# A change to a kernel

A Trainium2 kernel in raw Bass. Each change is traced through the code before it is run; then its result is given, and at the end why.

## The inputs

From the reference program:

~~~python
D_MODEL = 2048
BATCH = 1
SEQ = 256
DEPTH = 2
CHUNK = 64
N_EVEN = (DEPTH + 1) // 2
N_ODD = DEPTH // 2
DN_ALPHA = (2 * DEPTH) ** 0.25
DN_BETA = (8 * DEPTH) ** -0.25
LN_EPS = 1e-5
A_WIDTH = D_MODEL // 2
A_HEAD = 64
A_HEADS = A_WIDTH // A_HEAD
A_DECAY_LORA = 64
A_ICL_LORA = 64
A_GATE_LORA = 160
A_SIZES = (A_WIDTH, A_WIDTH, A_WIDTH, A_DECAY_LORA, A_ICL_LORA, A_GATE_LORA)
A_COLS = sum(A_SIZES)
A_GN_EPS = 64e-5
B_WIDTH = D_MODEL // 2
B_BLOCKS = 16
B_BLOCK = B_WIDTH // B_BLOCKS
B_CONV = 4
B_C = 8.0
B_COLS = 2 * B_WIDTH
EVEN_COLS = A_COLS + B_COLS
C_HEADS = 16
C_HEAD_DIM = 128
C_Q_RANK = 512
C_KV_RANK = 256
IDX_HEADS = 16
IDX_DIM = 64
TOPK_MAX = 256
Q_BLOCK = 128
ODD_SIZES = (C_Q_RANK, C_KV_RANK, IDX_DIM, IDX_HEADS)
ODD_COLS = sum(ODD_SIZES)
REL_BUCKETS = 32
REL_MAX_DIST = 128
D_FF = 5632
FFN_CONV = 3
PLE_DIM = 256
HEAD_DIM = 128
BLOCK = 128
WINDOW = 128
RMS_EPS = 1e-6
NEG_INF = -1e30
SWA_HEADS = 8
SWA_KV_HEADS = 2
MLA_HEADS = 4
MLA_V_DIM = 128
def setup_inputs(seed=0):
    out = dict(first_inputs(seed))
    for name, value in second_inputs(seed + 1).items():
        if name != "x":
            out[name + "_2"] = value
    return out
def setup_inputs(seed=0):
    import zlib
    import numpy as np
    out = dict(_drawn_inputs(seed))
    spreads = {}
    factors = {'rel_bias': 3.522,
     'ffn_conv_b': 5.077,
     'a_w2': 8.0,
     'a_a0': 6.912,
     'a_k_k': 8.0,
     'a_k_a': 8.0,
     'a_gn_g': 8.0,
     'a_gn_b': 8.0,
     'b_conv_b': 3.688,
     'b_b_r': 8.0,
     'b_b_i': 8.0,
     'c_q_norm': 8.0,
     'c_kv_norm': 8.0,
     'c_kidx_g': 8.0,
     'c_kidx_b': 8.0,
     'norm_g_2': 4.74,
     'swa_sink_2': 8.0,
     'mla_q_norm_2': 8.0,
     'mla_kv_norm_2': 8.0,
     'diff_subln_2': 8.0,
     'final_norm_2': 2.863}
    for name, (base, spread) in spreads.items():
        noise = np.random.default_rng([zlib.crc32(name.encode()), seed]).standard_normal(out[name].shape)
        drawn = base * np.exp(spread * noise) if base else spread * noise
        out[name] = __import__('jax').numpy.asarray(drawn.astype(out[name].dtype))
    for name, factor in factors.items():
        out[name] = (out[name] * factor).astype(out[name].dtype)
    return out
~~~

## The kernel

This version passes the check below. Parts that the changes do not touch are left out, as marked.

~~~python
from contextlib import ExitStack
import numpy as np
import concourse.bass as bass
from concourse import mybir
T = 256
P = 128
D = 2048
DT = D // P
DFF = 5632
FT = DFF // P
DEPTH = 2
ALPHA = float((2 * DEPTH) ** 0.25)
AT = 8
C = 64
SPL = 19456
# ... lines 16 to 20 left out
SCR = 2 * (HHW + FC * 2 * P) - 2 * T
PI_BELOW = 3.1415925
# ... lines 23 to 41 left out
VCOL, NVEC = columns(VECS)
# ... lines 43 to 52 left out
UNITS = {"ev_in": (22, 1), "ev_out": (8, 1), "up0": (FT, 1), "down0": (8, 4), "pp0": (8, 0), "pg0": (8, 1),
# ... lines 54 to 57 left out
SPLIT = ["ev_in", "ev_out", "up0", "down0", "pg0", "od_in", "od_out", "up1", "down1", "pg1",
# ... lines 59 to 61 left out
    def add(name, n=1):
# ... lines 63 to 73 left out
    for tt in range(2):
        add(f"kbt{tt}", 4)
        for half in range(2):
# ... lines 77 to 128 left out
def build(nc, dram, out, stop=99):
# ... lines 130 to 132 left out
    AX = mybir.AxisListType
    ds = bass.ds
    JOB = mixer_jobs()
# ... lines 136 to 139 left out
    for name, n, _ in WEIGHTS:
        PIECE0[name], UNIT0[name], STEP0[name] = g, u, s
        if name in UNITS:
            units, per = UNITS[name]
# ... lines 144 to 152 left out
        else:
            last = {"bd": ("bd", 7), "lora": ("lg", 3), "uv": ("V", 15)}[name]
# ... lines 155 to 157 left out
    with ctx:
        def sb(name, words):
            return ctx.enter_context(nc.sbuf_tensor(name, [P, words], F))
# ... lines 161 to 167 left out
        posr = sb("posr", T)
        posc = sb("posc", 2)
        posi = ctx.enter_context(nc.sbuf_tensor("posi", [P, T + 2], mybir.dt.int32))
        small = sb("small", 128)
        pc = sb("pc", 8 * 4)
        FR = mybir.dt.float32r
        arena = nc.sbuf_base + (-nc.sbuf_base) % 32
        sb("arena", 2 * DT * T + SCR + 2 * T)
        X = DT * T
        def named(name, at_, width, dt=F):
            return nc.alloc_sbuf_tensor_at(name, [P, width], dt, offset=arena + 4 * at_)
        xa, xb, scr = named("xa", 0, X), named("xb", X, X), named("scr", 2 * X, SCR)
        xa_r, xb_r = named("xa_r", 0, X, FR), named("xb_r", X, X, FR)
        scr_r, spl_r = named("scr_r", 2 * X, SPL, FR), named("spl_r", 2 * X + SPL, 8192, FR)
# ... lines 182 to 189 left out
        def v(name, i=0, n=1):
            return vec[:, VCOL[name] + i:VCOL[name] + i + n]
# ... lines 192 to 208 left out
        S = {n: ctx.enter_context(nc.semaphore(n)) for n in names}
# ... lines 210 to 274 left out
        RL = scr[:, 22016:24064].rearrange("p (b h t) -> p b h t", b=4, h=2)
        PB = scr[:, 24064:25216].rearrange("p (b t) -> p b t", b=3)
        PT = scr[:, 25216:25984].rearrange("p (b t) -> p b t", b=2)
        OL = scr[:, 25984:27008].rearrange("p (b r t) -> p b r t", b=2, r=2)
        CT = tiles(27008, 2)
        WT = scr[:, 27520:27552].rearrange("p (q j) -> p q j", q=2)
        BV = scr[:, 24064:24448]
        HH = tiles(0, FT)
        GU = scr[:, 11264:11264 + 3 * 512].rearrange("p (b x t) -> p b x t", b=3, x=2)
        PP = tiles(0, 16)
        PIN = tiles(16896, 2)
        SG = scr[:, 4096:4096 + 1536].rearrange("p (b x) -> p b x", b=3)
        PR = tiles(0, 46)
        QM = tiles(11776, 6)
        KV = tiles(13312, 8)
        VT = scr[:, 15360:17920].rearrange("p (a s c) -> p a s c", a=10, s=2)
        DIST = tiles(17920, 2)
        DISTS = tiles(18432, 2)
        RC, RS = vec[:, VCOL["cw0"]:VCOL["cw0"] + T], vec[:, VCOL["cw0"] + T:VCOL["cw0"] + 2 * T]
        Y2 = PR[:, 30:46]
        SQ2 = tiles(19456, 16)
        P2 = scr[:, 23552:25088].rearrange("p (b q t) -> p b q t", b=3, q=2)
        PT2 = scr[:, 25088:26112].rearrange("p (b s t) -> p b s t", b=2, s=2)
        OD = tiles(26112, 4)
# ... lines 299 to 304 stand in the diff
                     for h in range(2)] for o in (0, 2048))
        DHI, DLO = ([dsp_r[:, FC * P * (2 * h + o):FC * P * (2 * h + o + 1)].rearrange("p (k n) -> p k n", n=P)
                     for h in range(2)] for o in range(2))
        HHI = scr_r[:, 0:HHW].rearrange("p (a t) -> p a t", t=T)
# ... lines 309 to 313 left out
        def low_part(c):
            return HLO[:, low_slot(HCUT[c]):low_slot(HCUT[c]) + HCUT[c + 1] - HCUT[c], :]
# ... lines 316 to 321 stand in the diff
            return tensor[:, at_:at_ + DT * T].rearrange("p (a t) -> p a t", t=T)
        RHS = {"ev_in": (xav, rtiles(scr_r, 8960), rtiles(scr_r, 13056)),
               "ev_out": (YT, rtiles(scr_r, 8960), rtiles(scr_r, 0)),
               "up0": (xav, rtiles(scr_r, 12800), rtiles(xb_r, 0)),
               "pg0": (xav, rtiles(scr_r, 8192), rtiles(scr_r, 12288)),
               "od_in": (xbv, rtiles(scr_r, 6144), rtiles(scr_r, 10240)),
               "od_out": (QQ, rtiles(scr_r, 6144), rtiles(scr_r, 10240)),
               "up1": (xbv, rtiles(scr_r, 12800), rtiles(xa_r, 0)),
# ... lines 330 to 336 stand in the diff
            def constants():
                sp.dma_start(vec[:, :], dram["vec"]).then_inc(S["in_vec"], 16)
                sp.dma_start(mat[:, :], dram["mat"]).then_inc(S["in_mat"], 16)
                sp.dma_start(relb[0:32, :], dram["relb"]).then_inc(S["in_mat"], 16)
                sp.dma_start(posi[:, :], dram["posi"]).then_inc(S["in_mat"], 16)
            def embedding(l):
                sp.wait_ge(S["g_done"], STEP0[f"pp{l}"])
                sp.dma_start(PIN, dram["p"][l]).then_inc(S["in_p"], 16)
            def load(name, k):
                g = PIECE0[name] + k
                words = dram[name].shape[2]
                if g >= R3:
                    sem, value = piece_done[g - R3]
                    sp.wait_ge(S[sem], value)
                sp.dma_start(slot_of(g)[:, 0:words], dram[name][k]).then_inc(w_ready[g % R3], 16)
            def stream(name, n, before=None):
# ... lines 353 to 362 left out
                with sp.Fori(0, q) as i:
                    for k in range(R3):
                        g = PIECE0[name] + R3 + k
                        sem, value = piece_done[g - R3]
                        sp.wait_ge(S[sem], i * (R3 * (2 if name in SPLIT else 1)) + value)
# ... lines 368 to 380 left out
            if stop < 2:
                sp.wait_ge(S["x_ready"], 1)
                sp.dma_start(out, xa[:, :]).then_inc(S["out_done"], 16)
                sp.wait_ge(S["out_done"], 16)
                return
            ffn(0)
            if stop < 4:
                sp.wait_ge(S["x_ready"], 3)
                sp.dma_start(out, xb[:, :]).then_inc(S["out_done"], 16)
                sp.wait_ge(S["out_done"], 16)
                return
            stream("od_in", 4)
            sp.wait_ge(S["bv_w"], 1)
            sp.dma_start(dram["bias_scratch"], BV[0:16, :]).then_inc(S["bias_out"], 16)
            sp.wait_ge(S["bias_out"], 16)
            skewed = bass.AP(dram["bias_scratch"].tensor, dram["bias_scratch"].offset, [[1, P], [384, 16], [1, T]])
            sp.dma_start(BR, skewed).then_inc(S["in_bias"], 16)
# ... lines 398 to 403 left out
            if stop < 5:
                sp.wait_ge(S["x_ready"], 4)
                sp.dma_start(out, xb[:, :]).then_inc(S["out_done"], 16)
                sp.wait_ge(S["out_done"], 16)
                return
            ffn(1)
            if stop < 6:
                sp.wait_ge(S["x_ready"], 6)
                sp.dma_start(out, xa[:, :]).then_inc(S["out_done"], 16)
                sp.wait_ge(S["out_done"], 16)
                return
            for l in range(2):
                stream(f"in2{l}", 23)
                load(f"muq{l}", 0)
                load(f"mukv{l}", 0)
                stream(f"out2{l}", 8)
            sp.wait_ge(S["h_ready"], 3)
            sp.dma_start(out, xb[:, :]).then_inc(S["out_done"], 16)
            sp.wait_ge(S["out_done"], 16)
        @block.tensor
        def _(pe):
            mm = nc.tensor.matmul
# ... lines 426 to 444 stand in the diff
                            one = mm(out_, WLO[half][:, kk, :], rhi[:, kk, :], start=False, stop=kk == DT - 1)
                        one.then_inc(S["g_done"], 1)
# ... lines 447 to 451 left out
            def down(name):
                g0, u0, l = PIECE0[name], UNIT0[name], int(name[4])
                def unit(k, i):
                    u = u0 + k
                    pe.wait_ge(bank_free[u % R3], i * 2 + (2 * (u // R3) + 2))
                    for piece in range(4):
                        pe.wait_ge(S["hh_hi"], 6 * l + H_SPLIT[piece])
                        for half in range(2):
                            out_ = unit_bank(u)[:, half * T:(half + 1) * T]
                            ready = at(HALF0[name] + 2 * piece + half + 1, k, i, 8)
                            first, last = not (piece or half), piece == 3
                            pe.wait_ge(S["w_hi"], ready)
                            for kk in range(FC):
                                mm(out_, DHI[half][:, kk, :], HHI[:, piece * FC + kk, :],
                                   start=first and kk == 0, stop=False, skip_group_check=True)
                            for kk in range(FC):
                                mm(out_, DHI[half][:, kk, :], HLO[:, low_slot(piece * FC + kk), :],
# ... lines 469 to 493 left out
            def done(one):
                one.then_inc(S["mb_done"], 1)
# ... lines 496 to 575 left out
            for tt in range(2):
# ... lines 577 to 634 left out
                for c in (2 * tt, 2 * tt + 1):
# ... lines 636 to 672 left out
                    if c < 3:
                        b = open_job((f"s{c}", 0))
                        for h in range(16):
                            rows = slice(64 * (h % 2), 64 * (h % 2) + 64)
                            o = b[rows, (h // 2) * 64:(h // 2 + 1) * 64]
                            cols = slice(64 * h, 64 * h + 64)
# ... lines 679 to 800 left out
            for l in range(2):
# ... lines 802 to 837 left out
                for t in range(20 + 3):
# ... lines 839 to 864 left out
                    if 0 <= e < 20 and (e < 12 or e % 2):
# ... lines 866 to 871 left out
                        b = open_job((f"O{l}", e))
# ... lines 873 to 877 left out
                product(f"out2{l}")
            rms(2)
        @block.scalar
        def _(act):
            A = nc.scalar.activation
# ... lines 883 to 903 stand in the diff
                        last = SPLIT[SPLIT.index(name) - 1]
                        mixed = halves_of(last)[2] != kt
                        act.wait_ge(S["g_done"], STEP0[last] + HALF0[name] - HALF0[last] - (0 if mixed else 1 - half))
                        act.wait_ge(S["w_lo"], HALF0[name] - (0 if mixed else 1 - half))
                    A(high[half], w[:, :, half * P:(half + 1) * P], ACT.Copy).then_inc(S["w_hi"], 1)
# ... lines 909 to 914 left out
            def down(l):
# ... lines 916 to 918 left out
                for piece, parts in enumerate(((2,), (3, 4), (5,), ())):
                    split(name, piece, 0, 4)
# ... lines 921 to 924 left out
                def unit(k, i):
                    for piece in range(4):
                        split(name, 4 * (k + 1) + piece, i, 4)
                rounds(act, 7, unit)
            def walk(name, n, unit, k0=0):
                def body(k, i):
                    if not (isinstance(i, int) and k0 + k + 1 >= UNITS[name][0]):
                        split(name, k0 + k + 1, i)
                    unit(k0 + k, i)
                if k0 + n == UNITS[name][0]:
                    rounds(act, n - 1, body)
                    body(n - 1, 0)
                else:
                    rounds(act, n, body)
            def job_wait(key):
                j = JOB[key]
                act.wait_ge(S["mb_done"], j + 1)
# ... lines 942 to 985 left out
            A(spl[:, 0:8], spl[:, 0:8], ACT.Exp, scale=-1.0).then_inc(S["lam_e"], 1)
# ... lines 987 to 997 left out
            for i in range(8):
                A(KZ[:, i, :], ZK[:, i, :], ACT.Copy, scale=v("kk", i)).then_inc(S["kk_r"], 1)
                A(GG[:, i, :], ZK[:, i, :], ACT.Square, scale=v("kk", i)).then_inc(S["kk_sq"], 1)
# ... lines 1001 to 1021 left out
            A(AA[:, :, :], T1[:, :, :], ACT.Exp).then_inc(S["rg_exp"], 1)
# ... lines 1023 to 1045 left out
            for k in range(4):
                b = job_wait(("vt", k))
                A(scr[:, 13056 + 512 * k:13056 + 512 * (k + 1)], b[:, :], ACT.Copy).then_inc(S["v_tok"], 1)
            for n in range(3):
                act.wait_ge(S["cum_l"], n + 1)
                src = (T2, KM, KM)[n]
                A(T2[:, :, :], src[:, :, :], ACT.Exp, scale=(1.0, 1.0, -1.0)[n]).then_inc(S["cum_e"], 1)
# ... lines 1053 to 1057 left out
            for tt in range(2):
                for k in range(4):
# ... lines 1060 to 1062 left out
                    A(scr[:, 512 * k:512 * (k + 1)], b[:, :], ACT.Copy).then_inc(job_free(JOB[(f"kbt{tt}", k)]), 1)
# ... lines 1064 to 1071 left out
                for c in (2 * tt, 2 * tt + 1):
                    ch = slice(64 * (c % 2), 64 * (c % 2) + 64)
# ... lines 1074 to 1076 left out
                        if part == 0:
                            act.wait_ge(S["saq"], c + 1)
                        A(SAQ[ch, 512 * part:512 * (part + 1)], b[ch, :], ACT.Copy).then_inc(job_free(JOB[key]), 1)
# ... lines 1080 to 1087 stand in the diff
            if stop < 2:
                return
            ffn(0, xav)
# ... lines 1091 to 1093 left out
            split("od_in", 0, 0)
            rhs("od_in")
            walk("od_in", 4, lambda k, i: None)
# ... lines 1097 to 1103 left out
            for k in range(16):
                u = UNIT0["uk"] + k
                act.wait_ge(S["g_done"], STEP0["uk"] + k + 1)
                A(QA[:, k, :, :].rearrange("p r t -> p (r t)"), unit_bank(u)[:, :], ACT.Copy, scale=float(128 ** -0.5))\
# ... lines 1108 to 1120 left out
            for t in range(16 + 3):
                if t < 16:
                    act.wait_ge(S["at_max"], t + 1)
                    for qt in range(2):
                        ns = P * (qt + 1)
                        seg = PB[:, t % 3, P * qt:P * qt + ns]
                        A(seg, seg, ACT.Exp, bias=small[:, 2 + qt + 8 * (t % 3):3 + qt + 8 * (t % 3)],
                          accum_out=small[:, 4 + qt + 8 * (t % 3):5 + qt + 8 * (t % 3)]).then_inc(S["at_exp"], 1)
                if 0 <= t - 3 < 16:
                    h = t - 3
                    b = job_wait(("O", h))
                    if h >= 2:
                        act.wait_ge(S["mb_done"], JOB[("V", h - 2)] + 1)
                    A(OL[:, h % 2, :, :].rearrange("p r t -> p (r t)"), b[:, :], ACT.Copy)\
                        .then_inc(job_free(JOB[("O", h)]), 1)
            split("od_out", 0, 0)
            act.wait_ge(S["yc_done"], 1)
            rhs("od_out")
            walk("od_out", 8, lambda k, i: None)
            split("up1", 0, 0)
            layer_norm(2, xav)
            if stop < 5:
                return
# ... lines 1144 to 1154 stand in the diff
                    A(SQ2[:, 4 * part:4 * part + 4, :], xav[:, 4 * part:4 * part + 4, :], ACT.Square)\
                        .then_inc(S["h_sq"], 1)
                act.wait_ge(S["h_var"], n + 1)
                A(rstd[:, 0:T], rstd[:, 0:T], ACT.Sqrt).then_inc(S["h_std"], 1)
            for l in range(2):
# ... lines 1160 to 1168 stand in the diff
                    u = UNIT0[name] + 15 + k
                    if k >= R3:
                        act.wait_ge(S["g2_act"], 8 * l + k - R3 + 1)
                    A(G2[:, k % R3, :], unit_bank(u)[:, :], ACT.Sigmoid).then_inc(bank_free[u % R3], 1)
                for k in range(15, 23):
                    walk(name, 1, gate2, k)
# ... lines 1175 to 1183 left out
                for t in range(20):
# ... lines 1185 to 1189 left out
                    for q in range(2):
                        A(P2[:, t % 3, q, :], src[:, q, :], ACT.Exp, bias=small[:, b3 + 2 + q:b3 + 3 + q],
                          scale=float(sc), accum_out=small[:, b3 + 4 + q:b3 + 5 + q]).then_inc(S["t_exp"], 1)
# ... lines 1193 to 1207 stand in the diff
        def _(ve):
            V = nc.vector
            chain = [0]
            def link(ins):
                chain[0] += 1
                ins.then_inc(S["dve"], 1)
                ve.wait_ge(S["dve"], chain[0])
            def linked(ins, sem, value):
                ins.then_inc(sem, 1)
                ve.wait_ge(sem, value)
            def tt(out, a, b, op):
                return V.tensor_tensor(out, a, b, op)
            def ts(out, a, s1, s2=None, op0=ALU.mult, op1=ALU.bypass):
                return V.tensor_scalar(out, a, s1, s2, op0, op1) if s2 is not None else V.tensor_scalar(out, a, s1, None, op0)
            def stt(out, a, s, b, op0=ALU.mult, op1=ALU.add):
                return V.scalar_tensor_tensor(out=out, in0=a, scalar=s, in1=b, op0=op0, op1=op1)
            def unit_wait(name, k, i):
                ve.wait_ge(S["g_done"], at(STEP0[name] + steps_of(name), k, i, steps_of(name)))
# ... lines 1226 to 1240 stand in the diff
                        .then_inc(S["w_lo"], 1)
            def walk(name, n, unit, k0=0):
                def body(k, i):
                    if not (isinstance(i, int) and k0 + k + 1 >= UNITS[name][0]):
                        split(name, k0 + k + 1, i)
                    unit(k0 + k, i)
                if k0 + n == UNITS[name][0]:
                    rounds(ve, n - 1, body)
                    body(n - 1, 0)
                else:
                    rounds(ve, n, body)
            def job_wait(key):
                j = JOB[key]
                ve.wait_ge(S["mb_done"], j + 1)
# ... lines 1255 to 1260 left out
            split("ev_in", 0, 0)
            ve.wait_ge(S["in_vec"], 16)
            ve.wait_ge(S["in_mat"], 48)
            link(ts(omm[:, :], v("mu", 0, 27), -1.0, 1.0, ALU.mult, ALU.add))
# ... lines 1265 to 1267 left out
            stt(spl[:, 0:8], v("lam", 0, 8), -1.0, v("lam", 0, 8), ALU.mult, ALU.max).then_inc(S["setup"], 1)
# ... lines 1269 to 1334 left out
            ts(LD[:, :, :], LD[:, :, :], 1.3e-35, None, ALU.max).then_inc(S["rg_a2"], 1)
# ... lines 1336 to 1352 left out
            tt(T2[:, :, :], KM[:, :, :], LD[:, :, :], ALU.subtract).then_inc(S["cum_l"], 1)
# ... lines 1354 to 1382 left out
            def group_norm_mean(n):
                for k in range(2):
                    b = job_wait((f"gnm{n}", k))
                    if k == 0:
                        ve.wait_ge(S["mb_done"], JOB[(f"gnm{n}", 1)] + 1)
# ... lines 1388 to 1416 left out
            for th in range(2):
                tok = slice(th * P, (th + 1) * P)
                for half in range(2):
                    for g in range(2):
                        for x in range(4):
# ... lines 1422 to 1424 left out
                            if x == 0 and (half or g):
                                pg = (half, g - 1) if g else (half - 1, 1)
                                ve.wait_ge(S["mb_done"], JOB[(f"gv{th}{pg[0]}{pg[1]}", 0)] + 1)
# ... lines 1428 to 1439 left out
                    for lv in range(6):
                        for g in range(2):
                            h0 = 8 * half + 4 * g
                            if lv:
                                ve.wait_ge(S["mb_done"], JOB[(f"u{th}{half}{g}{lv - 1}", 0)] + 1)
# ... lines 1445 to 1449 left out
                        for g in range(2):
# ... lines 1451 to 1459 left out
                            elif lv < 5:
                                for part in range(2):
                                    key = (f"m{th}{half}{g}{lv}", part)
                                    b = job_wait(key)
                                    if part == 0:
                                        ve.wait_ge(S["mb_done"], JOB[(f"m{th}{half}{g}{lv}", 1)] + 1)
# ... lines 1466 to 1511 left out
            def low_hidden(l, c):
                ve.wait_ge(S["hh_r"], 6 * l + c + 1)
                tt(low_part(c), hidden_part(HH, c), low_part(c).bitcast(F), ALU.subtract).then_inc(S["hh_lo"], 1)
            def residual(name, x, dst, scale=ALPHA):
                def unit(k, i):
# ... lines 1517 to 1519 left out
                    stt(pick_tile(dst, idx, 2), pick_tile(x, idx, 2), scale,
                        unit_bank(u)[:, :].rearrange("p (a t) -> p a t", a=2)).then_inc(bank_free[u % R3], 2)
                if name[:4] == "down":
                    for piece, parts in enumerate(((2,), (3, 4), (5,), ())):
                        split(name, piece, 0, 4)
                        for c in parts:
                            low_hidden(int(name[4]), c)
                    def body(k, i):
                        for piece in range(4):
                            split(name, 4 * (k + 1) + piece, i, 4)
                        unit(k, i)
                    rounds(ve, 7, body)
# ... lines 1532 to 1538 stand in the diff
                ve.engine_nop().then_inc(S["resid"] if scale != 1.0 else S["x_ready"],
                                                            8 if scale != 1.0 else 1)
            def layer_norm(n, res, dst, gain, bias, col):
                split(("up0", "pg0", "up1", "pg1")[n], 0, 0)
                b = job_wait((f"ln{n}_mean", 0))
                for part in range(4):
                    sl = slice(4 * part, 4 * part + 4)
                    stt(res[:, sl, :], repeat(b[:, 0:T], 4), -1.0 / D, res[:, sl, :]).then_inc(S["ln_cent"], 1)
# ... lines 1547 to 1550 left out
                linked(ts(rstd[:, 0:T], b[:, 0:T], 1.0 / D, 1e-5, ALU.mult, ALU.add), S["ln_var"], n + 1)
# ... lines 1552 to 1554 left out
                for part in range(4):
                    for i in range(4 * part, 4 * part + 4):
                        one = stt(dst[:, i, :], res[:, i, :], v(gain, col + i), rstd[:, 0:T], ALU.mult, ALU.mult)
                    link(one)
                    for i in range(4 * part, 4 * part + 4):
                        one = ts(dst[:, i, :], dst[:, i, :], v(bias, col + i), None, ALU.add)
# ... lines 1561 to 1563 left out
            def ffn(l, x, res):
                name = f"up{l}"
                per = 3 * 4
# ... lines 1567 to 1630 left out
            ts(rstd[:, T:2 * T], b[:, T:2 * T], 1.0 / 256, 1e-6, ALU.mult, ALU.add).then_inc(job_free(JOB[("dn", 0)]), 1)
# ... lines 1632 to 1646 left out
            ts(CC[:, 6, :], CC[:, 6, :], v("kib"), None, ALU.add).then_inc(S["k_n"], 1)
# ... lines 1648 to 1684 left out
            for t in range(16 + 5):
                if t < 16:
                    b = job_wait(("L", t))
                    b3 = 8 * (t % 3)
                    for qt in range(2):
                        ns = P * (qt + 1)
                        V.tensor_tensor_reduce(out=PB[:, t % 3, P * qt:P * qt + ns], in0=b[:, P * qt:P * qt + ns],
                                               in1=KEEP[:, qt, 0:ns], scale=1.0, scalar=-3.0e38, op0=ALU.add, op1=ALU.max,
                                               accum_out=small[:, b3 + qt:b3 + qt + 1]).then_inc(S["dve"], 1)
                    chain[0] += 2
                    ve.wait_ge(S["dve"], chain[0])
                    ts(small[:, b3 + 2:b3 + 4], small[:, b3:b3 + 2], -1.0).then_inc(S["at_max"], 1)
                    ve.engine_nop().then_inc(job_free(JOB[("L", t)]), 1)
                if 0 <= t - 1 < 16:
# ... lines 1699 to 1701 left out
                    link(V.reciprocal(small[:, b3 + 6:b3 + 8], small[:, b3 + 4:b3 + 6]))
                    for qt in range(2):
                        seg = PB[:, h % 3, P * qt:P * qt + P * (qt + 1)]
                        one = ts(seg, seg, small[:, b3 + 6 + qt:b3 + 7 + qt])
                    one.then_inc(S["at_p"], 1)
                if 0 <= t - 2 < 16:
                    h = t - 2
                    b = job_wait(("PT", h))
                    if h >= 2:
                        ve.wait_ge(S["mb_done"], JOB[("O", h - 2)] + 1)
# ... lines 1712 to 1715 left out
                    V.tensor_copy(QQ[:, h, :], b[:, 0:T]).then_inc(job_free(JOB[("V", h)]), 1)
# ... lines 1717 to 1721 left out
            if stop < 5:
                return
            ffn(1, xbv, xav)
# ... lines 1725 to 1763 stand in the diff
                linked(ts(rstd[:, 0:T], b[:, 0:T], 1.0 / D, 1e-6, ALU.mult, ALU.add), S["h_var"], n + 1)
                ve.engine_nop().then_inc(job_free(JOB[key]), 1)
                ve.wait_ge(S["h_std"], n + 1)
# ... lines 1767 to 1773 stand in the diff
                def copy(k, i):
                    unit_wait(name, k, i)
                    u = UNIT0[name] + k
                    V.tensor_copy(pick_tile(PR, index(k, i, 2), 2),
# ... lines 1778 to 1784 stand in the diff
                    ve.wait_ge(bank_free[u % R3], 2 * (u // R3) + 3)
                    linked(tt(PR[:, 30 + 2 * k:32 + 2 * k, :].rearrange("p a t -> p (a t)"), G2[:, k % R3, :],
                              unit_bank(u)[:, :], ALU.mult), S["g2_act"], 8 * l + k + 1)
                    ve.engine_nop().then_inc(bank_free[u % R3], 1)
                for k in range(15, 23):
                    walk(name, 1, gate2, k)
                key = (f"mn{l}", 0)
                b = job_wait(key)
                link(ts(rstd[:, 0:T], b[:, 0:T], 1.0 / 384, 1e-6, ALU.mult, ALU.add))
                linked(ts(rstd[:, T:2 * T], b[:, T:2 * T], 1.0 / 256, 1e-6, ALU.mult, ALU.add), S["m_e"], l + 1)
# ... lines 1795 to 1797 left out
                for i in range(5):
                    gain = v("mqn", 3 * l + i) if i < 3 else v("mkvn", 2 * l + i - 3)
                    side = 0 if i < 3 else T
                    one = stt(PR[:, 12 + i, :], PR[:, 12 + i, :], gain, rstd[:, side:side + T], ALU.mult, ALU.mult)
# ... lines 1802 to 1818 left out
                for t in range(20 + 4):
                    if t < 20:
# ... lines 1821 to 1837 left out
                        ts(small[:, b3 + 2:b3 + 4], small[:, b3:b3 + 2], float(-scale)).then_inc(S["t_max"], 1)
                    e = t - 1
                    if 0 <= e < 20:
# ... lines 1841 to 1844 left out
                        if e < 8:
                            link(tt(small[:, b3 + 4:b3 + 6], small[:, b3 + 4:b3 + 6], small[:, b3 + 6:b3 + 8], ALU.add))
                        link(V.reciprocal(small[:, b3 + 6:b3 + 8], small[:, b3 + 4:b3 + 6]))
                        pe_ = P2[:, e % 3]
                        inv = small[:, b3 + 6:b3 + 8].rearrange("p (q o) -> p q o", o=1).broadcast_to([P, 2, T])
                        if e < 12 or e % 2 == 0:
                            linked(tt(pe_, pe_, inv, ALU.mult), S["t_p"], 20 * l + e + 1)
                        else:
                            link(tt(pe_, pe_, inv, ALU.mult))
                            linked(stt(pe_, pe_, small[:, 44 + l:45 + l], P2[:, (e - 1) % 3]), S["t_p"], 20 * l + e + 1)
                    e = t - 2
                    if 0 <= e < 20 and (e < 12 or e % 2):
# ... lines 1857 to 1861 left out
                        if prev >= 0:
                            pe_item = prev if prev < 12 else 13 + 2 * (prev - 12)
                            ve.wait_ge(S["mb_done"], JOB[(f"O{l}", pe_item)] + 1)
                        V.tensor_copy(PT2[:, slot].rearrange("p s t -> p (s t)"), b[:, :]).then_inc(job_free(JOB[key]), 1)
                    e = t - 3
                    if 0 <= e < 20 and (e < 12 or e % 2):
                        key = (f"O{l}", e)
                        b = job_wait(key)
                        if e < 12:
# ... lines 1871 to 1876 stand in the diff
                    b = job_wait(key)
                    ts(PT2[:, k].rearrange("p s t -> p (s t)"), b[:, :], 1.0 / 128, 1e-6, ALU.mult, ALU.add)\
# ... lines 1879 to 1883 left out
                init = 0.8 - 0.6 * float(np.exp(-0.3 * l))
                rn = PT2[:, :, :, :].rearrange("p b s t -> p (b s) t")
                link(V.reciprocal(rn, rn))
                link(stt(OD[:, :, :], OD[:, :, :], v("sub", l), rn, ALU.mult, ALU.mult))
                stt(Y2[:, 12:16, :], OD[:, :, :], 1.0 - init, PR[:, 42:46, :], ALU.mult, ALU.mult).then_inc(S["mixed"], 1)
                residual(f"out2{l}", xav, xav, 1.0)
            rms(2, "fn", 0)
def _tiled(w, kt, cols):
    w = w.reshape(-1, kt, P, w.shape[1] // cols, cols)
    return np.ascontiguousarray(w.transpose(3, 0, 2, 1, 4).reshape(-1, P, kt * cols))
# ... lines 1894 to 1922 left out
def _layout(a):
# ... lines 1924 to 1945 left out
    d["ev_out"] = _tiled(a["ev_w_out"][0], 16, 256)
# ... lines 1947 to 1954 left out
        part = [w[:, o[i]:o[i + 1]] for i in range(12)]
# ... lines 1956 to 1971 left out
    inv = (10000.0 ** (-np.arange(0, 64, 2, dtype=np.float32) / np.float32(64))).astype(np.float32)
    part = {
# ... lines 1974 to 1983 left out
        "dlam": rep(a["diff_lambda_2"]), "inv": np.tile(inv, 4)[:, None],
        "rsign": np.tile(np.repeat(np.float32([-1, 1]), 32), 2)[:, None],
# ... lines 1986 to 1995 left out
    data = _layout({k: np.asarray(v) for k, v in inputs.items()})
# ... lines 1997 to 2008 left out
~~~

## The check

Each version is built for the chip and then run in the instruction-level simulator with its race detector on. The run must end, and the outputs must be finite and agree with the reference within bounds. A version can fail by a data race, a semaphore race, a deadlock, NaN or inf, wrong values, a read of memory that it has not written, or a refusal by the build. The simulator fills memory that was never written with NaN and refuses most reads of bytes that still belong to an earlier tile.

## Change 1, to the kernel above

~~~diff
--- before.py
+++ after.py
@@ -299,6 +299,7 @@
         TMP = scr[:, 23552:24832]
         KR1 = scr[:, 27136:27392]
         RT = scr[:, 26112:26880]
+        ANG = scr[:, 15872:16640]
         G2 = scr[:, 15872:17408].rearrange("p (b x) -> p b x", b=3)
         AG = scr[:, 23552:24832].rearrange("p (a t) -> p a t", t=T)
         WHI, WLO = ([spl_r[:, 4096 * h + o:4096 * h + o + 2048].rearrange("p (k n) -> p k n", n=P)
@@ -316,6 +317,8 @@
         def hidden_part(tensor, c):
             return tensor[:, HCUT[c]:HCUT[c + 1], :]
         R_SPLIT = [name for name in SPLIT if name[:4] != "down"]
+        def parts_of(name):
+            return (2, 3, 0, 1) if name == "ev_out" else (0, 1, 2, 3)
         def halves_of(name):
             return (DHI, DLO, FC) if name[:4] == "down" else (WHI, WLO, DT)
         def rtiles(tensor, at_):
@@ -330,7 +333,7 @@
                "pg1": (xbv, rtiles(scr_r, 8192), rtiles(scr_r, 12288))}
         for l in range(2):
             RHS[f"in2{l}"] = (xbv, rtiles(scr_r, 11776), rtiles(xb_r, 0))
-            RHS[f"out2{l}"] = (Y2, rtiles(scr_r, 11776), rtiles(xb_r, 0))
+            RHS[f"out2{l}"] = (Y2, rtiles(scr_r, 0), rtiles(xb_r, 0))
         @block.sync
         def _(sp):
             sp.dma_start(xa[:, :], dram["x"]).then_inc(S["in_x"], 16)
@@ -426,19 +429,20 @@
             def product(name, n_units=None, k0=0):
                 u0, n = UNIT0[name], R_SPLIT.index(name)
                 _, rhi, rlo = RHS[name]
+                tile_order = [4 * part + j for part in parts_of(name) for j in range(4)]
                 def unit(k, i):
                     u = u0 + k
                     pe.wait_ge(bank_free[u % R3], i * 2 + (2 * (u // R3) + 2))
                     for half in range(2):
                         out_ = unit_bank(u)[:, half * T:(half + 1) * T]
                         pe.wait_ge(S["w_hi"], at(HALF0[name] + half + 1, k, i, 2))
-                        for kk in range(DT):
-                            if k + half == 0 and kk % 4 == 0:
-                                pe.wait_ge(S["r_hi"], 4 * n + kk // 4 + 1)
-                            mm(out_, WHI[half][:, kk, :], rhi[:, kk, :], start=kk == 0, stop=False)
-                        for kk in range(DT):
-                            if k + half == 0 and kk % 4 == 0:
-                                pe.wait_ge(S["r_lo"], 4 * n + kk // 4 + 1)
+                        for i_, kk in enumerate(tile_order):
+                            if k + half == 0 and i_ % 4 == 0:
+                                pe.wait_ge(S["r_hi"], 4 * n + i_ // 4 + 1)
+                            mm(out_, WHI[half][:, kk, :], rhi[:, kk, :], start=i_ == 0, stop=False)
+                        for i_, kk in enumerate(tile_order):
+                            if k + half == 0 and i_ % 4 == 0:
+                                pe.wait_ge(S["r_lo"], 4 * n + i_ // 4 + 1)
                             mm(out_, WHI[half][:, kk, :], rlo[:, kk, :], start=False, stop=False)
                         pe.wait_ge(S["w_lo"], at(HALF0[name] + half + 1, k, i, 2))
                         for kk in range(DT):
@@ -883,21 +887,23 @@
             count = [0]
             def unit_wait(name, k, i):
                 act.wait_ge(S["g_done"], at(STEP0[name] + steps_of(name), k, i, steps_of(name)))
-            def rhs(name):
+            def rhs(name, first=0, last=4):
                 src, hi, _ = RHS[name]
-                for part in range(4):
+                for part in parts_of(name)[first:last]:
+                    if name[:3] == "in2":
+                        act.wait_ge(S["h_ready"], 4 * int(name[3]) + part + 1)
                     if name[:2] in ("up", "pg"):
                         act.wait_ge(S["x_part"], 4 * (2 * (name[2] == "1") + (name[:2] == "pg")) + part + 1)
                     sl = slice(4 * part, 4 * part + 4)
                     A(hi[:, sl, :], src[:, sl, :], ACT.Copy).then_inc(S["r_hi"], 1)
-            def split(name, k, i, per=1):
+            def split(name, k, i, per=1, which=(0, 1)):
                 g = PIECE0[name] + k
                 high, _, kt = halves_of(name)
                 def value(first):
                     return first + 2 * k if isinstance(i, int) else i * (2 * R3 * per) + (first + 2 * k)
                 act.wait_ge(w_ready[g % R3], i * (16 * per) + 16 * (g // R3 + 1))
                 w = wt(g, kt, 2 * P)
-                for half in range(2):
+                for half in which:
                     if k or not isinstance(i, int):
                         act.wait_ge(S["g_done"], value(STEP0[name] - 1 + half))
                     elif HALF0[name]:
@@ -1080,8 +1086,9 @@
             group_norm(1)
             act.wait_ge(S["mb_done"], JOB[("gnv1", 1)] + 1)
             split("ev_out", 0, 0)
+            rhs("ev_out", 0, 2)
             act.wait_ge(S["mixed"], 1)
-            rhs("ev_out")
+            rhs("ev_out", 2)
             walk("ev_out", 8, lambda k, i: None)
             split("up0", 0, 0)
             layer_norm(0, xbv)
@@ -1144,11 +1151,6 @@
             ffn(1, xbv)
             if stop < 6:
                 return
-            act.wait_ge(S["dl_s"], 1)
-            A(small[:, 40:44], small[:, 40:44], ACT.Exp).then_inc(S["dl_e"], 1)
-            act.wait_ge(S["rope_r"], 1)
-            A(RS, RS, ACT.Sin).then_inc(S["sincos"], 1)
-            A(RC, RC, ACT.Sin).then_inc(S["sincos"], 1)
             def rms(n):
                 act.wait_ge(S["x_ready"], 6 + n)
                 for part in range(4):
@@ -1160,9 +1162,15 @@
                 rms(l)
                 name = f"in2{l}"
                 split(name, 0, 0)
-                act.wait_ge(S["h_ready"], l + 1)
                 rhs(name)
-                walk(name, 15, lambda k, i: None)
+                walk(name, 5, lambda k, i: None)
+                if l == 0:
+                    act.wait_ge(S["dl_s"], 1)
+                    A(small[:, 40:44], small[:, 40:44], ACT.Exp).then_inc(S["dl_e"], 1)
+                    act.wait_ge(S["rope_r"], 1)
+                    A(RS, RS, ACT.Sin).then_inc(S["sincos"], 1)
+                    A(RC, RC, ACT.Sin).then_inc(S["sincos"], 1)
+                walk(name, 10, lambda k, i: None, 5)
                 def gate2(k, i):
                     unit_wait(name, k, i)
                     k -= 15
@@ -1193,15 +1201,18 @@
                     if t < 8:
                         A(small[:, b3 + 6:b3 + 8], small[:, b3 + 2:b3 + 4], ACT.Exp, bias=v("sink", 8 * l + t))\
                             .then_inc(S["t_exp"], 1)
+                split(f"out2{l}", 0, 0, 1, (0,))
                 for h in range(4):
                     act.wait_ge(job_free(JOB[(f"O{l}", 13 + 2 * h)]), freed(JOB[(f"O{l}", 13 + 2 * h)]))
                 A(P2[:, 0:2, :, :].rearrange("p b q t -> p (b q) t"), OD[:, :, :], ACT.Square).then_inc(S["d_sq"], 1)
                 act.wait_ge(S["d_e"], l + 1)
                 A(PT2[:, :, :, :].rearrange("p b s t -> p (b s t)"), PT2[:, :, :, :].rearrange("p b s t -> p (b s t)"),
                   ACT.Sqrt).then_inc(S["d_q"], 1)
+                act.wait_ge(S["mb_done"], JOB[(f"O{l}", 19)] + 1)
+                rhs(f"out2{l}", 0, 3)
                 act.wait_ge(S["mixed"], 2 + l)
-                rhs(f"out2{l}")
-                split(f"out2{l}", 0, 0)
+                rhs(f"out2{l}", 3)
+                split(f"out2{l}", 0, 0, 1, (1,))
                 walk(f"out2{l}", 8, lambda k, i: None)
             rms(2)
         @block.vector
@@ -1226,15 +1237,15 @@
             def rhs(name):
                 src, hi, lo = RHS[name]
                 n = R_SPLIT.index(name)
-                for part in range(4):
+                for j, part in enumerate(parts_of(name)):
                     sl = slice(4 * part, 4 * part + 4)
-                    ve.wait_ge(S["r_hi"], 4 * n + part + 1)
+                    ve.wait_ge(S["r_hi"], 4 * n + j + 1)
                     tt(lo[:, sl, :], src[:, sl, :], hi[:, sl, :].bitcast(F), ALU.subtract).then_inc(S["r_lo"], 1)
-            def split(name, k, i, per=1):
+            def split(name, k, i, per=1, which=(0, 1)):
                 g = PIECE0[name] + k
                 high, low, kt = halves_of(name)
                 w = wt(g, kt, 2 * P)
-                for half in range(2):
+                for half in which:
                     first = HALF0[name] + half + 1 + 2 * k
                     ve.wait_ge(S["w_hi"], first if isinstance(i, int) else i * (2 * R3 * per) + first)
                     tt(low[half], w[:, :, half * P:(half + 1) * P], high[half].bitcast(F), ALU.subtract)\
@@ -1532,7 +1543,7 @@
                     unit(7, 0)
                 else:
                     rhs(name)
-                    split(name, 0, 0)
+                    split(name, 0, 0, 1, (1,) if name[:4] == "out2" else (0, 1))
                     walk(name, 8, unit)
                 for un in range(UNIT0[name] + 5, UNIT0[name] + 8):
                     ve.wait_ge(bank_free[un % R3], 2 * (un // R3) + 4)
@@ -1725,39 +1736,44 @@
             if stop < 6:
                 return
             ve.wait_ge(S["x_ready"], 6)
-            V.tensor_copy(posr[:, :], posi[:, 0:T])
-            link(V.tensor_copy(posc[:, :], posi[:, T:T + 2]))
-            for q in range(2):
-                link(ts(DIST[:, q, :], posr[:, :], posc[:, q:q + 1], None, ALU.subtract))
-                link(stt(DIST[:, q, :], DIST[:, q, :], -1.0, DIST[:, q, :], ALU.mult, ALU.max))
-            link(ts(DISTS[:, :, :], DIST[:, :, :], float(P), 1e32, ALU.is_gt, ALU.mult))
-            tt(DISTS[:, :, :], DISTS[:, :, :], DIST[:, :, :], ALU.add)
-            ang, turns, half_pi = RT[:, 0:T], RT[:, T:2 * T], RT[:, 2 * T:3 * T]
-            MAGIC = 12582912.0
-            TWO_PI = 2.0 * float(np.pi)
-            C1, C2 = 6.28125, 1.93500518798828125e-3
-            C3 = TWO_PI - C1 - C2
-            link(ts(ang, posr[:, :], v("inv")))
-            link(ts(turns, ang, 1.0 / TWO_PI, MAGIC, ALU.mult, ALU.add))
-            link(ts(turns, turns, -MAGIC, None, ALU.add))
-            for part in (C1, C2, C3):
-                link(stt(ang, turns, -part, ang))
-            link(ts(RS, ang, PI_BELOW, -PI_BELOW, ALU.min, ALU.max))
-            link(ts(half_pi, ang, float(np.pi / 2), None, ALU.is_gt))
-            link(stt(half_pi, half_pi, -TWO_PI, ang))
-            link(ts(half_pi, half_pi, float(np.pi / 2), None, ALU.add))
-            link(ts(RC, half_pi, PI_BELOW, -PI_BELOW, ALU.min, ALU.max))
-            ve.engine_nop().then_inc(S["rope_r"], 1)
-            dl = v("dlam", 0, 512).rearrange("p (n x d) -> p n x d", n=4, x=2)
-            link(tt(RT[:, 0:T].rearrange("p (n d) -> p n d", n=4), dl[:, :, 0, :], dl[:, :, 1, :], ALU.mult))
-            linked(V.reduce_sum(small[:, 40:44], RT[:, 0:T].rearrange("p (n d) -> p n d", n=4), axis=AX.X), S["dl_s"], 1)
-            ve.wait_ge(S["dl_e"], 1)
-            for l in range(2):
-                init = 0.8 - 0.6 * float(np.exp(-0.3 * l))
-                link(tt(small[:, 44 + l:45 + l], small[:, 41 + 2 * l:42 + 2 * l], small[:, 40 + 2 * l:41 + 2 * l], ALU.subtract))
-                link(ts(small[:, 44 + l:45 + l], small[:, 44 + l:45 + l], -init, None, ALU.add))
-            ve.wait_ge(S["sincos"], 2)
-            link(ts(RS, RS, v("rsign")))
+            ang, turns, half_pi = ANG[:, 0:T], ANG[:, T:2 * T], ANG[:, 2 * T:3 * T]
+            def distances():
+                V.tensor_copy(posr[:, :], posi[:, 0:T])
+                link(V.tensor_copy(posc[:, :], posi[:, T:T + 2]))
+                for q in range(2):
+                    link(ts(DIST[:, q, :], posr[:, :], posc[:, q:q + 1], None, ALU.subtract))
+                    link(stt(DIST[:, q, :], DIST[:, q, :], -1.0, DIST[:, q, :], ALU.mult, ALU.max))
+                link(ts(DISTS[:, :, :], DIST[:, :, :], float(P), 1e32, ALU.is_gt, ALU.mult))
+                link(tt(DISTS[:, :, :], DISTS[:, :, :], DIST[:, :, :], ALU.add))
+            def angles():
+                magic = 12582912.0
+                two_pi = 2.0 * float(np.pi)
+                c1, c2 = 6.28125, 1.93500518798828125e-3
+                link(ts(ang, posr[:, :], v("inv")))
+                link(ts(turns, ang, 1.0 / two_pi, magic, ALU.mult, ALU.add))
+                link(ts(turns, turns, -magic, None, ALU.add))
+                for part in (c1, c2, two_pi - c1 - c2):
+                    link(stt(ang, turns, -part, ang))
+                link(ts(RS, ang, PI_BELOW, -PI_BELOW, ALU.min, ALU.max))
+            def angles_of_cosine():
+                link(ts(half_pi, ang, float(np.pi / 2), None, ALU.is_gt))
+                link(stt(half_pi, half_pi, -2.0 * float(np.pi), ang))
+                link(ts(half_pi, half_pi, float(np.pi / 2), None, ALU.add))
+                link(ts(RC, half_pi, PI_BELOW, -PI_BELOW, ALU.min, ALU.max))
+                ve.engine_nop().then_inc(S["rope_r"], 1)
+                dl = v("dlam", 0, 512).rearrange("p (n x d) -> p n x d", n=4, x=2)
+                link(tt(ANG[:, 0:T].rearrange("p (n d) -> p n d", n=4), dl[:, :, 0, :], dl[:, :, 1, :], ALU.mult))
+                linked(V.reduce_sum(small[:, 40:44], ANG[:, 0:T].rearrange("p (n d) -> p n d", n=4), axis=AX.X),
+                       S["dl_s"], 1)
+            def lambdas():
+                ve.wait_ge(S["dl_e"], 1)
+                for l in range(2):
+                    init = 0.8 - 0.6 * float(np.exp(-0.3 * l))
+                    link(tt(small[:, 44 + l:45 + l], small[:, 41 + 2 * l:42 + 2 * l], small[:, 40 + 2 * l:41 + 2 * l],
+                            ALU.subtract))
+                    link(ts(small[:, 44 + l:45 + l], small[:, 44 + l:45 + l], -init, None, ALU.add))
+                ve.wait_ge(S["sincos"], 2)
+                link(ts(RS, RS, v("rsign")))
             def rms(n, gain, col):
                 key = (f"rms{n}", 0)
                 b = job_wait(key)
@@ -1767,7 +1783,8 @@
                 link(V.reciprocal(rstd[:, 0:T], rstd[:, 0:T]))
                 for i in range(DT):
                     one = stt(xbv[:, i, :], xav[:, i, :], v(gain, col + i), rstd[:, 0:T], ALU.mult, ALU.mult)
-                one.then_inc(S["h_ready"], 1)
+                    if i % 4 == 3:
+                        one.then_inc(S["h_ready"], 1)
             for l in range(2):
                 rms(l, "ng", 16 * l)
                 name = f"in2{l}"
@@ -1778,7 +1795,11 @@
                                   unit_bank(u)[:, :].rearrange("p (a t) -> p a t", a=2)).then_inc(bank_free[u % R3], 2)
                 rhs(name)
                 split(name, 0, 0)
-                walk(name, 15, copy)
+                for k, between in enumerate((None, distances, angles, angles_of_cosine, None, lambdas)):
+                    walk(name, 1, copy, k)
+                    if between and l == 0:
+                        between()
+                walk(name, 9, copy, 6)
                 def gate2(k, i):
                     k -= 15
                     u = UNIT0[name] + 15 + k
@@ -1871,6 +1892,7 @@
                             tt(Y2[:, e, :], b[:, 0:T], PR[:, 30 + e, :], ALU.mult).then_inc(job_free(JOB[key]), 1)
                         else:
                             V.tensor_copy(OD[:, (e - 12) // 2, :], b[:, 0:T]).then_inc(job_free(JOB[key]), 1)
+                split(f"out2{l}", 0, 0, 1, (0,))
                 ve.wait_ge(S["mb_done"], JOB[(f"O{l}", 19)] + 1)
                 for k in range(2):
                     key = (f"dn{l}", k)
~~~

### Trace

1. The hunks, in order.
- `ANG = scr[:, 15872:16640]` is a new name over part of `G2`.
- `parts_of` gives (2, 3, 0, 1) for `ev_out`, else plain order.
- `RHS["out2{l}"]` high part moves from scr 11776 to scr 0.
- PE `product` walks `tile_order` and counts `r_hi`/`r_lo` by position.
- ACT `rhs` takes `first, last`, and for `in2` waits `h_ready` at `4 * l + part + 1`. ACT `split` takes `which`.
- ACT `ev_out`: two parts are rounded before `mixed`.
- ACT: the lambda Exp and both Sin move from before `rms` into `in20`, after five units. The wait `h_ready >= l + 1` goes, and the walk of 15 becomes 5 + 10.
- ACT `out2`: half 0 is split early, three parts are rounded before `mixed`, half 1 is split late.
- DVE `rhs` and `split` follow the same orders; `residual` splits half 1 only for `out2`.
- DVE: the distance, angle and lambda work becomes functions called between units of `in20`; scratch moves from `RT` to `ANG`.
- DVE `rms`: `h_ready` goes up at i = 3, 7, 11, 15, so four times per call.
- DVE `in2` walk becomes six single units plus nine; DVE splits half 0 of `out2` early.

2. `tile_order` for `ev_out` is 8..15, 0..7. Position 0 waits `r_hi >= 4n + 1`, met when ACT finishes part 2, and tile 8 belongs to part 2. Position 12 waits 4n + 4, part 1, tiles 4..7. `start=i_ == 0` falls on tile 8, once per half. The third loop over `range(DT)` uses `rhi` in plain order, after all four waits. DVE waits `4 * n + j + 1` with the same list. This closes on `for j, part in enumerate(parts_of(name))`.

3. Does early rounding of `ev_out` parts 2 and 3 race? The destination is scr 8960 + 2048 = 11008 to 13056, and the source is YT tiles 8..15. The last readers of that range and the writer of those tiles are in left-out lines. ACT has waited for `("gnv1", 1)` first. The printed lines decide nothing more, and no finding is drawn.

4. `ANG` bytes: `in2` high parts end at 11776 + 4096 = 15872, so `ANG` at 15872 touches none of them. PR ends at 46 * 256 = 11776. DIST is 17920..18432, DISTS 18432..18944, below SPL at 19456. `G2` overlaps `ANG`, but ACT writes it from unit 15 on, after waiting `dl_s`, which is raised by the last `ANG` reader `V.reduce_sum(small[:, 40:44], ANG...)`. No overlap is left.

5. Does moving Exp and Sin cause a circular wait? ACT walks units 0..4, splitting pieces 1..5, and then waits `dl_s` and `rope_r`. DVE raises both after unit 3, needing splits up to piece 4, which ACT has made. DVE unit 4 splits piece 5, also made. After unit 5 DVE waits `dl_e` and `sincos`; its split of piece 6 in unit 5 needs ACT's next walk, which begins after the Sin instructions. ACT needs nothing from DVE beyond unit 3 to get there, other than low splits already passed. `bank_free` for PE units comes from DVE copies 0..4, which precede. Sequence: DVE unit 5 waits `w_hi` for piece 6, ACT issues Exp and Sin, then piece 6. It advances.

6. Loop values of the divided walks: for ACT n = 10, k0 = 5, the body sees k0 + k + 1 = 6, 7, 8. The wait `i * (2 * R3 * per) + (first + 2 * k)` advances by 2 per unit, and `w_ready` by 16 per R3 pieces. Starting at 5 only shifts the constant. The body of `rounds` is left out; on its printed use the arithmetic holds.

7. Early half 0 of `out2`: WHI[0] and WLO[0] cover 19456..23552. P2 is 23552..25088, PT2 25088..26112, OD 26112..27136, all in half 1's 23552..27648. ACT raises `w_hi` for half 0, DVE waits HALF0 + 1 and raises `w_lo`; half 1 follows on both, so counts stay in order. Half 1 on ACT follows `mixed >= 2 + l`, raised by the DVE `stt` that reads OD, after DVE's own PT2 and P2 readers, with `link` between the earlier ones, and after DVE's `job_wait` on the `dn` jobs. That region is clear.

8. Early rounding for `out2`: parts 0..2 read Y2 tiles 0..11 = PR 30..41. DVE writes them in `tt(Y2[:, e, :]...)` for e < 12, before the copies for items 13..19 whose `job_free` ACT waits on. Part 3 (PR 42..45) waits for `mixed`. The destination 0..4096 is PR 0..15, the projected queries and related tiles. `act.wait_ge(S["mb_done"], JOB[(f"O{l}", 19)] + 1)` follows the attention matmuls. The low part goes to xb after `r_hi`. Some other readers of PR 0..15 may be in left-out lines; nothing printed objects.

9. `h_ready` now. DVE raises it four times per `rms`: after `rms(0)` it is 4, after `rms(1)` 8, after `rms(2)` 12. ACT for `in20` waits 1, 2, 3, 4 and for `in21` 5, 6, 7, 8. These match. The in-place low subtraction into xb waits for `r_hi`, which follows ACT's read of the part. Is there another waiter?

10. There is, on the sync queue, and the diff has no hunk there: `sp.wait_ge(S["h_ready"], 3)` followed by `sp.dma_start(out, xb[:, :])`. Before the change, 3 meant the third `rms` was finished. Now 3 is reached at i = 11 of `rms(0)`, and the final value is 12. The wait therefore passes as soon as sync arrives.

11. When does sync arrive? It first issues `stream("out21", 8)`. The last load is held by `sp.wait_ge(S[sem], value)` on `piece_done[g - R3]`, the use of a piece three before. With 8 pieces that is piece 4 of `out21`. After that load is issued, nothing printed holds sync but the weakened wait. Units 5..7, the residual, the squares, `h_var`, `h_std` and the 16 `stt(xbv[:, i, :], xav[:, i, :], ...)` of `rms(2)` are all later.

12. So the output DMA reads all of xb while the final DVE writes of `rms(2)` to the same bytes have no order with it. No DVE wait in printed `rms` names `out_done`. The Trainium skill's DMA page makes a completion semaphore the ordering tool, and here the producer's increments do not cover the read. xb at that time holds the `out21` low parts, so the output would be wrong too. The detector sees unordered read and write on every schedule.

13. Is it a semaphore race instead? All `h_ready` increments come from one DVE queue in order, so the count is not ambiguous; it is too small. No hang results, since the wait is easily met.

14. Ranking: the certain fault is the output DMA racing `rms(2)` on xb; wrong values would be the next symptom. Step 3's unseen tenants are only possible faults. The forecast is a data race on xb at the end of the kernel.

Verdict before the run: it fails with a data race (chance of passing: 3 in 100).

### Result

The version read memory that it had not written, or went out of bounds.

~~~text
RuntimeError: Attempt to read data for sbuf tensor xb_50 (id: 20) accessed memory that's potentially conflicting with
  - xb_r_53 (line 178, 
~~~

## Trying a fix

Steps 10 to 12 found this: sync's closing DMA reads xb_50 (id 20), while bytes last written through xb_r_53, the message's line 178, still hold `out21` low parts. The repair must make sync wait for the twelfth `h_ready` increment.

~~~diff
--- before.py
+++ after.py
@@ -421,5 +421,5 @@
                 load(f"mukv{l}", 0)
                 stream(f"out2{l}", 8)
-            sp.wait_ge(S["h_ready"], 3)
+            sp.wait_ge(S["h_ready"], 12)
             sp.dma_start(out, xb[:, :]).then_inc(S["out_done"], 16)
             sp.wait_ge(S["out_done"], 16)
~~~

Three calls of DVE `rms` raise `h_ready` four times each, so 12 comes only with the last write of `rms(2)`, and xb is whole when the DMA reads it. The ACT waits stop at 8 and stay right. The count is reachable, so no hang is expected. What remains is a fault hidden in left-out lines, such as another user of the bytes that the early rounding of `ev_out` or `out2` overwrites. Chance of passing: 88 in 100.

The patched version passed the check.

The pass confirms that the final wait was the fault: with 12, the refused read is gone and no second failure shows in the simulator; the patched version was not run on a chip. The patch cures the fault, restoring the order the old count of 3 gave. It adds no order beyond that and keeps every part of the change. No other printed wait on `h_ready` needs mending.

## Why change 1 failed

A wait for at least a count protects a read by itself only if the count cannot be reached before an increment that comes after the writes being read. This comes from the code's `wait_ge` and its `then_inc` lines. Before the change, one increment per `rms` made 3 mean that the third call was finished.

A chip could be harmed: by the code, nothing orders the final normalization before the output read, so low parts or a mixture could be stored.

The trace in hindsight. Steps 10 and 11 reached the faulty wait. Steps 12 and 14 misnamed how it fails. Step 12 wrote that "xb at that time holds the `out21` low parts" and still claimed that the detector "sees unordered read and write on every schedule", with wrong values as the next symptom. It assumed that the race report comes before the ownership check.

The printed code had the answer: `xb_r` is a second tensor at the offset of `xb`, `rtiles(xb_r, 0)` is the low destination, and the check refuses a read of bytes that belong to an earlier tile. The DMA can be refused at its read, before any later `stt` write gives a race.

Step 4 ended "No overlap is left" without testing `VT = scr[:, 15360:17920]`, which contains all of `ANG` at 15872 to 16640. The patched version keeps that overlap and passes the simulator. The possible tenants of step 3 are likewise unchanged there; step 3 named no definite fault.

To carry over. When a change raises a semaphore several times where it was raised once, recount every wait on it on all queues, including the final output DMA. If the early read lands on bytes last written under an aliasing tensor name, weigh the ownership refusal before a race.
